# A change to a kernel

A Trainium2 kernel in Tile for eight cores. Each change is traced through the code before it is run; then its result is given, and at the end why.

## The inputs

From the reference program:

~~~python
D_MODEL = 2048
BATCH = 1
SEQ = 256
DEPTH = 1
ATTN_WIDTH = D_MODEL // 2
CONV_WIDTH = D_MODEL - ATTN_WIDTH
D_MIX = ATTN_WIDTH + CONV_WIDTH
DIFF_HEAD_DIM = 64
N_DIFF_HEADS = ATTN_WIDTH // (2 * DIFF_HEAD_DIM)
CONV_KERNEL = 31
Q_BLOCK = 128
PEER_HEADS = 8
PEER_KEYS = 128
N_EXPERTS = PEER_KEYS * PEER_KEYS
PEER_TOPK = 16
PEER_KEY_DIM = 256
PEER_TOK_BLOCK = 64
EPS = 1e-6
IN_COLS = 3 * ATTN_WIDTH + 2 * CONV_WIDTH
kernel_name = "hybrid_diffattn_conformer_peer_block"
_drawn_inputs = setup_float32
def setup_float32(seed: int = 0) -> dict:
    key = jax.random.key(0)
    ks = jax.random.split(key, 24)
    D = D_MODEL
    f32 = jnp.float32
    nrm = lambda k, shape, s: jax.random.normal(k, shape, f32) * s
    gain = lambda k, shape: 1.0 + nrm(k, shape, 0.05)
    return {
        "x": nrm(ks[0], (BATCH, SEQ, D), 1.0),
        "c": nrm(ks[1], (BATCH, D), 1.0),
        "w_ada": nrm(ks[2], (DEPTH, D, 6 * D), 0.2 * D ** -0.5),
        "b_ada": nrm(ks[3], (DEPTH, 6 * D), 0.01),
        "g_pre_mix": gain(ks[4], (DEPTH, D)),
        "g_post_mix": gain(ks[5], (DEPTH, D)),
        "g_pre_ffn": gain(ks[6], (DEPTH, D)),
        "g_post_ffn": gain(ks[7], (DEPTH, D)),
        "w_in": nrm(ks[8], (DEPTH, D, IN_COLS), D ** -0.5),
        "lambda_q1": nrm(ks[9], (DEPTH, DIFF_HEAD_DIM), 0.1),
        "lambda_k1": nrm(ks[10], (DEPTH, DIFF_HEAD_DIM), 0.1),
        "lambda_q2": nrm(ks[11], (DEPTH, DIFF_HEAD_DIM), 0.1),
        "lambda_k2": nrm(ks[12], (DEPTH, DIFF_HEAD_DIM), 0.1),
        "g_subln": gain(ks[13], (DEPTH, 2 * DIFF_HEAD_DIM)),
        "conv_w": nrm(ks[14], (DEPTH, CONV_KERNEL, CONV_WIDTH), CONV_KERNEL ** -0.5),
        "conv_b": nrm(ks[15], (DEPTH, CONV_WIDTH), 0.01),
        "conv_ln_g": gain(ks[16], (DEPTH, CONV_WIDTH)),
        "conv_ln_b": nrm(ks[17], (DEPTH, CONV_WIDTH), 0.01),
        "w_out": nrm(ks[18], (DEPTH, D_MIX, D), D_MIX ** -0.5),
        "peer_wq": nrm(ks[19], (DEPTH, D, PEER_HEADS * PEER_KEY_DIM), D ** -0.5),
        "peer_k1": nrm(ks[20], (DEPTH, PEER_KEYS, PEER_KEY_DIM // 2), (PEER_KEY_DIM // 2) ** -0.5),
        "peer_k2": nrm(ks[21], (DEPTH, PEER_KEYS, PEER_KEY_DIM // 2), (PEER_KEY_DIM // 2) ** -0.5),
        "peer_u": nrm(ks[22], (DEPTH, N_EXPERTS, D), D ** -0.5),
        "peer_v": nrm(ks[23], (DEPTH, N_EXPERTS, D), (PEER_HEADS * PEER_TOPK) ** -0.5),
    }
def setup_float32(seed=0):
    import zlib
    import numpy as np
    out = dict(_drawn_inputs(seed))
    spreads = {}
    factors = {'g_pre_mix': 3.672,
     'g_post_mix': 4.355,
     'g_post_ffn': 8.0,
     'lambda_q1': 8.0,
     'lambda_k1': 8.0,
     'lambda_k2': 31.777,
     'g_subln': 5.113,
     'conv_b': 8.0,
     'conv_ln_g': 5.733,
     'conv_ln_b': 8.0,
     'lambda_q2': 2.778}
    for name, (base, spread) in spreads.items():
        noise = np.random.default_rng([zlib.crc32(name.encode()), seed]).standard_normal(out[name].shape)
        drawn = base * np.exp(spread * noise) if base else spread * noise
        out[name] = __import__('jax').numpy.asarray(drawn.astype(out[name].dtype))
    for name, factor in factors.items():
        out[name] = (out[name] * factor).astype(out[name].dtype)
    return out
def setup_inputs():
    return {k: jnp.asarray(v).astype(jnp.bfloat16) for k, v in setup_float32(0).items()}
~~~

## The kernel

This version passes the check below. Parts that the changes do not touch are left out, as marked.

~~~python
import contextlib
import numpy as np
from concourse import bass, mybir
F32 = mybir.dt.float32
BF = mybir.dt.bfloat16
U32 = mybir.dt.uint32
ACT = mybir.ActivationFunctionType
ALU = mybir.AluOpType
AX = mybir.AxisListType
GROUPS = [list(range(8))]
EPS = 1e-6
LAMBDA_INIT = 0.8 - 0.6 * 1.0
NV = 9
NT = 20
U_EARLY, U_MID = 3, 12
CORES = ("core_a", "core_b", "hbm")
TT = range(2)
def input_shard_spec():
    last2 = (None, CORES)
    return {
        "w_ada": (None, CORES, None),
        "c": last2,
        "g_post_mix": last2,
        "g_pre_ffn": last2,
        "g_post_ffn": last2,
        "conv_w": (None, None, CORES),
        "conv_b": last2,
        "conv_ln_g": last2,
        "conv_ln_b": last2,
        "w_out": (None, None, CORES),
        "peer_wq": (None, None, CORES),
        "peer_u": (None, CORES, None),
        "peer_v": (None, CORES, None),
    }
class Exchange:
    def __init__(self, tc, outs):
        self.ctx = tc.collective(replica_groups=GROUPS, shared_outs=outs, sems=len(outs))
        self.cc = self.ctx.__enter__()
        self.n = 0
    def send(self, out, in_, pattern, form="repeat"):
        sem = self.cc.sems[self.n]
        self.n += 1
        inc = self.cc.remote_dma_broadcast_einops(out, in_, remote_sem=sem, **{form: pattern})
        self.cc.wait_inc(sem, inc, acquire=[out])
    def close(self):
        self.ctx.__exit__(None, None, None)
def kernel(tc, ins, outs):
# ... lines 48 to 50 left out
    bulk = []
    def pace(ins_, depth=2, after=None):
        if len(bulk) >= depth:
            tc.add_manual_dep(ins_.ins, bulk[-depth].ins.name, dep, reason="pace")
        if after is not None:
            tc.add_manual_dep(ins_.ins, after.ins.name, dep, reason="keep the queue clear for an exchange")
        bulk.append(ins_)
    def bulk_load(out, in_, depth=2, after=None):
        pace(sp.dma_start(out=out, in_=in_), depth, after)
    with contextlib.ExitStack() as st:
        K = st.enter_context(tc.sbuf_pool(name="keep", bufs=1))
        W = st.enter_context(tc.sbuf_pool(name="work", bufs=1))
        PS = st.enter_context(tc.psum_pool(name="ps", bufs=2))
        st.enter_context(tc.manual_schedule())
        def u4(shape, dt, name):
            return K.tile(list(shape), dt, name=name, tag="u4", bufs=16)
        def v4(shape, dt, name):
            return K.tile(list(shape), dt, name=name, tag="v4", bufs=NV)
        def o4(shape, dt, name):
            return K.tile(list(shape), dt, name=name, tag="o4", bufs=4)
        def w1(name, shape=(128, 256), dt=F32):
            return W.tile(list(shape), dt, name=name, tag="w1", bufs=10)
        def w2(name, shape=(128, 2, 256), dt=F32):
            return W.tile(list(shape), dt, name=name, tag="w2", bufs=5)
        def small(name, n=2, dt=F32):
            return K.tile([128, n], dt, name=name)
        def psum(tag, shape=(128, 512), dt=F32):
            return PS.tile(list(shape), dt, name=tag, bufs={"tr": 2, "mm": 4, "gg": 2}[tag])
        ident_f = K.tile([128, 128], F32, name="ident_f")
# ... lines 80 to 82 left out
        rowsA = K.tile([128, 128], BF, name="rowsA")
        rowsB = K.tile([128, 128], BF, name="rowsB")
        v.memset(rowsA[:], 0.0)
        v.memset(rowsB[:], 0.0)
        r128 = lambda ap: ap.rearrange("o (r q) -> (o r) q", q=128)
        ada_v = ins["w_ada"][0].rearrange("(k p) n -> p k n", p=128)
        def ada_load(i, start):
            pair = []
            for k in range(2):
                a = v4([128, 2048], BF, "ada")
                start(out=a[:], in_=ada_v[:, k, 2048 * i : 2048 * (i + 1)])
                pair.append(a)
            return pair
        adaA = [ada_load(i, sp.dma_start) for i in range(2)]
        s.dma_start(out=rowsA[48:50, :], in_=r128(ins["c"][:, :]))
        s.dma_start(out=rowsA[0:32, :], in_=r128(ins["b_ada"][:, 0:4096]))
        s.dma_start(out=rowsA[32:48, :], in_=r128(ins["g_pre_mix"][:, :]))
        x_nat = [u4([128, 2048], BF, "x_nat") for _ in TT]
        for tt in TT:
            sp.dma_start(out=x_nat[tt][:], in_=ins["x"][0, 128 * tt : 128 * tt + 128, :])
        pid = sp.partition_id()
# ... lines 104 to 111 left out
        ident_b = K.tile([128, 128], BF, name="ident_b")
        v.tensor_copy(ident_b[:], ident_f[:])
        ones_f = K.tile([128, 128], F32, name="ones_f")
        v.memset(ones_f[:], 1.0)
        brow = K.tile([1, 4], F32, name="brow")
        v.memset(brow[:], 0.0)
        upad = W.tile([128, 286], F32, name="upad")
        v.memset(upad[:, 0:30], 0.0)
        uhl = W.tile([128, 2, 288], BF, name="uhl")
        v.memset(uhl[:, :, 0:30], 0.0)
        def rsqrt(out, in_, scale, tmp):
            v.tensor_scalar(tmp, in_, scale, EPS, ALU.mult, ALU.add)
            s.activation(tmp, tmp, ACT.Sqrt)
            v.reciprocal(out, tmp)
        def rsqrt_newton(out, in_, scale, tmp):
            v.tensor_scalar(in_, in_, scale, EPS, ALU.mult, ALU.add)
            v.tensor_scalar(out.bitcast(U32), in_.bitcast(U32), 1, None, ALU.logical_shift_right)
            v.tensor_scalar(out.bitcast(U32), out.bitcast(U32), -1.0, float(0x5F3759DF), ALU.mult, ALU.add)
            for _ in range(3):
                v.tensor_tensor(tmp, out, out, ALU.mult)
                v.scalar_tensor_tensor(tmp, tmp, -0.5, in_, ALU.mult, ALU.mult)
                v.scalar_tensor_tensor(out, tmp, 1.5, out, ALU.add, ALU.mult)
        def bcast(cols, ps):
            for i, c_ in enumerate(cols):
                pe.matmul(ps[:, 128 * i : 128 * i + 128], c_.to_broadcast([128, 128]), ident_f[:], start=True, stop=True)
            return ps
        tp = psum("tr", (128, 128), BF)
        pe.transpose(tp[:], rowsA[:], ident_b[:])
        vecA = K.tile([128, 64], F32, name="vecA")
        v.tensor_copy(vecA[:], tp[:, 0:64])
        sig = small("sig")
        s.activation(sig[:], vecA[:, 48:50], ACT.Tanh, scale=0.5)
        v.tensor_scalar(sig[:], sig[:], 0.5, 0.5, ALU.mult, ALU.add)
        cs = small("cs")
        v.tensor_tensor(cs[:], sig[:], vecA[:, 48:50], ALU.mult)
        chl = K.tile([128, 2, 2], BF, name="chl")
        v.tensor_copy(chl[:, :, 0], cs[:])
        v.tensor_tensor(chl[:, :, 1], cs[:], chl[:, :, 0], ALU.subtract)
        def ada_mm(ps, cb0, a):
            for cb in range(16):
                for k in range(2):
                    pe.matmul(ps[:, cb0 + cb, :], a[k][:, 128 * cb : 128 * cb + 128], chl[:, k, :],
                              start=(k == 0), stop=(k == 1))
        mp1 = psum("mm", (128, 32, 2))
        ada_mm(mp1, 0, adaA[0])
        ada_mm(mp1, 16, adaA[1])
        m1p = small("m1p", 32)
        m1r = v.tensor_reduce(m1p[:], mp1[:], AX.X, ALU.add)
        m1g = K.tile([128, 8, 32], F32, name="m1g")
        ex = Exchange(tc, [m1g[:]])
        ex.send(m1g[:], m1p[:], "R p f -> S p R f")
        ex.close()
        win = {}
        win_v = ins["w_in"][0].rearrange("(k p) n -> p k n", p=128)
        for j in (4, 3, 0, 1, 2):
            win[j] = v4([128, 16, 128], BF, "win")
            bulk_load(win[j][:], win_v[:, :, bass.ds(pid * 128 + 1024 * j, 128)], after=m1r)
        g.dma_start(out=rowsB[39:41, :], in_=r128(ins["g_post_ffn"][:, :]))
        g.dma_start(
            out=rowsB[41:49, :],
# ... lines 172 to 174 left out
        lamv = K.tile([1, 4, 64], BF, name="lamv")
# ... lines 176 to 181 left out
        ssx = small("ssx")
        for tt in TT:
            junk = K.tile([128, 2048], BF, name="junk", tag="h2")
            s.activation(junk[:], x_nat[tt][:], ACT.Square, accum_out=ssx[:, tt : tt + 1])
        xT = [u4([128, 8, 256], BF, "xT") for _ in range(2)]
        def x_transpose(q):
            tp = psum("tr", (128, 4, 256), BF)
            for i in range(4):
                for tt in TT:
                    pe.transpose(tp[:, i, 128 * tt : 128 * tt + 128],
                                 x_nat[tt][:, 128 * (4 * q + i) : 128 * (4 * q + i + 1)], ident_b[:])
            v.tensor_copy(xT[q // 2][:, 4 * (q % 2) : 4 * (q % 2) + 4, :], tp[:])
        x_transpose(0)
        x_transpose(1)
# ... lines 196 to 198 left out
        gs = small("gs", 16)
        v.scalar_tensor_tensor(gs[:], mod1[:, 16:32], 1.0, vecA[:, 32:48], ALU.add, ALU.mult)
        hh = K.tile([128, 16, 2, 258], BF, name="hh", tag="b16")
        v.tensor_copy(hh[:, :, 0, 256], mod1[:, 0:16])
        v.tensor_tensor(hh[:, :, 0, 257], mod1[:, 0:16], hh[:, :, 0, 256], ALU.subtract)
        x_transpose(2)
        x_transpose(3)
        xd = lambda d: xT[d // 8][:, d % 8, :]
        for d in range(16):
            if d % 4 == 3:
                g.tensor_scalar(hh[:, d, 0, 0:256], xd(d), gs[:, d : d + 1], None, ALU.mult)
            else:
                s.activation(hh[:, d, 0, 0:256], xd(d), ACT.Copy, scale=gs[:, d : d + 1])
            v.scalar_tensor_tensor(hh[:, d, 1, 0:256], xd(d), gs[:, d : d + 1], hh[:, d, 0, 0:256], ALU.mult, ALU.subtract)
        rx, rtmp = small("rx"), small("rtmp")
        ssq = small("ssq")
        v.tensor_copy(ssq[:], ssx[:])
        rsqrt_newton(rx[:], ssq[:], 1.0 / 2048, rtmp[:])
        rel = K.tile([128, 384], F32, name="rel")
        ks = [slice(0, 128), slice(128, 384)]
        for tt in TT:
# ... lines 220 to 231 left out
        x_own = K.tile([128, 2, 256], BF, name="x_own")
# ... lines 233 to 236 left out
        k12 = K.tile([128, 2, 128], BF, name="k12")
        sp.dma_start(out=k12[:, 0, :], in_=ins["peer_k1"][0])
        sp.dma_start(out=k12[:, 1, :], in_=ins["peer_k2"][0])
        UT = {}
        uv = ins["peer_u"][0]
        def u_load(b):
            UT[b] = u4([128, 16, 128], BF, "ut")
            pace(sp.dma_start_transpose(out=UT[b][:], in_=uv[128 * b : 128 * b + 128, :]))
        for b in range(U_EARLY):
            u_load(b)
        def w256(name):
            out = []
            for i in range(2):
                w_ = v4([128, 8, 256], BF, name)
                bulk_load(w_[:], ins[name][0, 1024 * i : 1024 * i + 1024, :].rearrange("(k p) n -> p k n", p=128))
                out.append(w_)
            return out
        def proj_t(j):
            ps = psum("mm", (128, 258))
            for d in range(16):
                pe.matmul(ps[:], win[j][:, d, :], hh[:, d, 0, :], start=(d == 0), stop=False, skip_group_check=True)
                pe.matmul(ps[:, 0:256], win[j][:, d, :], hh[:, d, 1, 0:256], start=False, stop=(d == 15), skip_group_check=True)
            return ps
        def evac(ps, name):
            b_ = W.tile([128, 1], F32, name="pb", bufs=5)
            v.tensor_reduce(b_[:], ps[:, 256:258], AX.X, ALU.add)
            t_ = w1(name)
            v.tensor_tensor(t_[:], ps[:, 0:256], rb[:], ALU.mult)
            return t_, b_
        gate_ps = proj_t(4)
        rbp = bcast([rx[:, 0:1], rx[:, 1:2]], psum("gg", (128, 256)))
        rb = K.tile([128, 256], F32, name="rb")
        s.copy(rb[:], rbp[:])
        tp = psum("tr", (128, 128), BF)
        pe.transpose(tp[:], rowsB[:], ident_b[:])
        vec = K.tile([128, 64], F32, name="vec")
# ... lines 273 to 283 left out
        v.tensor_scalar(gt_[:], gt_[:], 0.5, 0.5, ALU.mult, ALU.add)
        a_ps = proj_t(3)
        at_, ab_ = evac(a_ps, "at_")
        v.scalar_tensor_tensor(upad[:, 30:286], at_[:], ab_[:], gt_[:], ALU.add, ALU.mult)
# ... lines 288 to 308 left out
        qT = qt_
        s.activation(qT[:], qt_[:], ACT.Identity, bias=qb_[:])
        k_ps = proj_t(1)
        yc = w2("yc")
        v.tensor_tensor(yc[:, 0, :], cps[:], last[0][:], ALU.add)
        s.activation(yc[:, 1, :], yc[:, 0, :], ACT.Square)
        ps = psum("gg", (128, 4))
        for tt in TT:
# ... lines 317 to 320 left out
        csg = K.tile([128, 8, 4], F32, name="csg")
# ... lines 322 to 325 left out
        m2g = K.tile([128, 8, 6], F32, name="m2g")
        xsg = K.tile([128, 8, 6], F32, name="xsg")
        h2 = K.tile([128, 2, 8, 2, 256], BF, name="h2", tag="h2")
        ex = Exchange(tc, [csg[:], yg[1, 0][:], yg[1, 1][:], m2g[:], yg[0, 0][:], yg[0, 1][:], xsg[:], h2[:, 0], h2[:, 1]])
        ex.send(csg[:], cst[:], "R p f -> S p R f")
        wout = w256("w_out")
        ada2 = [ada_load(i + 2, bulk_load) for i in range(2)]
        lp = K.tile([1, 2, 64], F32, name="lp")
        v.tensor_tensor(lp[:], lamv[:, 0:4:2, :], lamv[:, 1:4:2, :], ALU.mult)
        ls = K.tile([1, 2], F32, name="ls")
        v.tensor_reduce(ls[:], lp[:], AX.X, ALU.add)
        s.activation(ls[:], ls[:], ACT.Exp)
        v.tensor_scalar(brow[:, 0:1], ls[:, 0:1], ls[:, 1:2], LAMBDA_INIT, ALU.subtract, ALU.add)
        ps = psum("tr", (128, 4))
        pe.matmul(ps[:], ones_f[0:1, :], brow[:], start=True, stop=True)
        core = small("core", 4)
        v.tensor_copy(core[:], ps[:])
        neg_lam = small("neg_lam", 1)
        v.tensor_scalar(neg_lam[:], core[:, 0:1], -1.0, None, ALU.mult)
        gsub = small("gsub", 1)
        v.tensor_scalar(gsub[:], vec[:, 34:35], 1.0 - LAMBDA_INIT, None, ALU.mult)
        v.tensor_scalar(rel[:], rel[:], core[:, 1:2], None, ALU.mult)
        kt_, kb_ = evac(k_ps, "kt_")
        kT = kt_
        s.activation(kT[:], kt_[:], ACT.Identity, bias=kb_[:])
        sps = [psum("gg", (128, 384)), psum("mm", (128, 384))]
        v_ps = proj_t(2)
        for m in range(2):
            for tt in TT:
                pe.matmul(sps[m][:, ks[tt]], qT[64 * m : 64 * m + 64, 128 * tt : 128 * tt + 128],
                          kT[64 * m : 64 * m + 64, 0 : 128 * (tt + 1)], start=True, stop=True)
        sc = [w2("sc", (128, 384)) for _ in range(2)]
        mx, z_ = K.tile([128, 2, 2], F32, name="mx"), K.tile([128, 2, 2], F32, name="z_")
        for m in range(2):
            v.scalar_tensor_tensor(sc[m][:], sps[m][:], 0.125, rel[:], ALU.mult, ALU.add)
        for m in range(2):
            for tt in TT:
                v.tensor_reduce(mx[:, tt, m : m + 1], sc[m][:, ks[tt]], AX.X, ALU.max, negate=True)
        for m in range(2):
            for tt in TT:
                s.activation(sc[m][:, ks[tt]], sc[m][:, ks[tt]], ACT.Exp, bias=mx[:, tt, m : m + 1], accum_out=z_[:, tt, m : m + 1])
        vt_, vb_ = evac(v_ps, "vt_")
        s.activation(vt_[:], vt_[:], ACT.Identity, bias=vb_[:])
        ct = K.tile([128, 2, 2], F32, name="ct")
        v.tensor_reduce(ct[:].rearrange("p a b -> p (a b)"), csg[:].rearrange("p r f -> p f r"), AX.X, ALU.add)
        mean = small("mean")
        v.tensor_scalar(mean[:], ct[:, :, 0], 1.0 / 1024, None, ALU.mult)
        var = small("var")
        v.tensor_tensor(var[:], mean[:], mean[:], ALU.mult)
        v.scalar_tensor_tensor(var[:], ct[:, :, 1], 1.0 / 1024, var[:], ALU.mult, ALU.subtract)
        crs = small("crs")
        rsqrt_newton(crs[:], var[:], 1.0, rtmp[:])
        nmr = small("nmr")
        v.scalar_tensor_tensor(nmr[:], mean[:], -1.0, crs[:], ALU.mult, ALU.mult)
        b12 = psum("mm", (128, 2, 256))
        bcast([crs[:, 0:1], crs[:, 1:2]], b12[:, 0, :])
        bcast([nmr[:, 0:1], nmr[:, 1:2]], b12[:, 1, :])
        tp = psum("tr", (128, 2, 128))
        for tt in TT:
            pe.transpose(tp[:, tt, :], vt_[:, 128 * tt : 128 * tt + 128], ident_f[:])
        vv = w1("vv", (128, 2, 128))
        s.copy(vv[:], tp[:])
        yn = w1("yn")
        v.tensor_tensor(yn[:], yc[:, 0, :], b12[:, 0, :], ALU.mult)
        v.tensor_tensor(yn[:], yn[:], b12[:, 1, :], ALU.add)
# ... lines 391 to 395 left out
        yhl = {k: K.tile([128, 256], BF, name=f"yhl{k[0]}{k[1]}") for k in yg}
        def send_y(src, y):
            v.tensor_copy(yhl[src, 0][:], y)
            ex.send(yg[src, 0][:], yhl[src, 0][:], "R p t -> S p R t")
            v.tensor_tensor(yhl[src, 1][:], y, yhl[src, 0][:], ALU.subtract)
            ex.send(yg[src, 1][:], yhl[src, 1][:], "R p t -> S p R t")
        send_y(1, ys[:])
        dummy = K.tile([1, 1], F32, name="dummy")
# ... lines 404 to 406 left out
        for tt in TT:
            v.tensor_scalar(sc[0][:, ks[tt]], sc[0][:, ks[tt]], z_[:, tt, 0:1], None, ALU.mult)
        for tt in TT:
            v.scalar_tensor_tensor(sc[0][:, ks[tt]], sc[1][:, ks[tt]], z_[:, tt, 1:2], sc[0][:, ks[tt]], ALU.mult, ALU.add)
        tp = psum("tr", (128, 3, 128))
        for i in range(3):
            pe.transpose(tp[:, i, :], sc[0][:, 128 * i : 128 * i + 128], ident_f[:])
        aT = W.tile([128, 3, 128], F32, name="aT")
# ... lines 415 to 418 left out
        for tt in TT:
            for kb in range(tt + 1):
                pe.matmul(op[:, tt, :], aT[:, tt + kb, :], vv[:, kb, :], start=(kb == 0), stop=(kb == tt))
        ada_mm(mp2, 16, ada2[1])
        ada2.append(ada_load(4, bulk_load))
        wq = w256("peer_wq")
        so, ro, to = small("so"), small("ro"), small("to")
        jo = w1("jo", (128, 2, 128))
        for tt in TT:
            s.activation(jo[:, tt, :], op[:, tt, :], ACT.Square, accum_out=so[:, tt : tt + 1])
        rsqrt(ro[:], so[:], 1.0 / 128, to[:])
        on = w1("on", (128, 2, 128))
        tp = psum("tr", (128, 2, 128))
        for tt in TT:
# ... lines 433 to 436 left out
        def m2_cols(out, ps, q):
            v.tensor_reduce(out, ps[:, 16 * q : 16 * q + 16, :].rearrange("p (s j) h -> p s j h", j=2), AX.X, ALU.add)
        send_y(0, ya[:])
        ada_mm(mp2, 32, ada2[2])
        m2p = K.tile([128, 8, 6], F32, name="m2p")
        for q in range(3):
            m2_cols(m2p[:, :, 2 * q : 2 * q + 2], mp2, q)
        ex.n, n_m2 = 3, ex.n
        ex.send(m2g[:], m2p[:], "R p S f -> S p R f", "rearrange")
        ex.n = 6
        tp = psum("tr", (128, 2, 128), BF)
        pe.transpose(tp[:, 0, :], k12[:, 0, :], ident_b[:])
        pe.transpose(tp[:, 1, :], k12[:, 1, :], ident_b[:])
        keyT = K.tile([128, 2, 128], F32, name="keyT")
        s.copy(keyT[:], tp[:])
        mo = K.tile([128, 3, 2], F32, name="mo")
# ... lines 453 to 456 left out
        gs2 = small("gs2")
        v.scalar_tensor_tensor(gs2[:], mo[:, 2, :], 1.0, vec[:, 37:39], ALU.add, ALU.mult)
        mx_ps = [psum("mm", (128, 256)) for _ in TT]
        def out_mm(src, hl, tt):
            for r in range(8):
                pe.matmul(mx_ps[tt][:], yg[src, hl][:, r, 128 * tt : 128 * tt + 128], wout[src][:, r, :],
                          start=(src == 1 and r + hl == 0), stop=(src == 0 and r + hl == 8))
        for hl in range(2):
# ... lines 465 to 467 left out
        cmb = K.tile([128, 256], F32, name="cmb")
        s.copy(cmb[:], cmp_[:])
        for tt in TT:
            out_mm(0, 0, tt)
        for tt in TT:
            out_mm(0, 1, tt)
        mt = w2("mt")
        xst = K.tile([128, 2, 3], F32, name="xst")
        for tt in TT:
# ... lines 477 to 482 left out
        xs = K.tile([128, 2, 3], F32, name="xs")
        v.tensor_reduce(xs[:].rearrange("p a b -> p (a b)"), xsg[:].rearrange("p r f -> p f r"), AX.X, ALU.add)
        rm, t1, r1 = small("rm"), small("t1"), small("r1")
        rsqrt(rm[:], xs[:, :, 0], 1.0 / 2048, rtmp[:])
        v.tensor_tensor(t1[:], rm[:], xs[:, :, 2], ALU.mult)
        v.scalar_tensor_tensor(t1[:], xs[:, :, 1], 2.0, t1[:], ALU.mult, ALU.add)
        v.tensor_tensor(t1[:], t1[:], rm[:], ALU.mult)
        v.tensor_tensor(t1[:], t1[:], ssx[:], ALU.add)
        rsqrt(r1[:], t1[:], 1.0 / 2048, rtmp[:])
        x1, h2n = w2("x1"), w2("h2n")
        tp = psum("gg", (128, 2, 256))
        for tt in TT:
            v.scalar_tensor_tensor(x1[:, tt, :], mt[:, tt, :], rm[:, tt : tt + 1], x_own[:, tt, :], ALU.mult, ALU.add)
        for tt in TT:
            v.tensor_scalar(h2n[:, tt, :], x1[:, tt, :], r1[:, tt : tt + 1], None, ALU.mult)
            for j in range(2):
                pe.transpose(tp[:, j, 128 * tt : 128 * tt + 128], h2n[:, tt, 128 * j : 128 * j + 128], ident_f[:])
        h2o = [K.tile([128, 2, 256], BF, name=f"h2o{hl}") for hl in range(2)]
        h32 = w2("h32")
        for j in range(2):
            s.activation(h2o[0][:, j, :], tp[:, j, :], ACT.Identity, scale=gs2[:, j : j + 1], bias=mo[:, 1, j : j + 1])
            v.tensor_scalar(h32[:, j, :], tp[:, j, :], gs2[:, j : j + 1], mo[:, 1, j : j + 1], ALU.mult, ALU.add)
# ... lines 505 to 509 left out
        x1n = K.tile([128, 2, 256], BF, name="x1n")
        s.copy(x1n[:], x1[:])
        for b in range(U_EARLY, U_MID):
            u_load(b)
        qp = [psum("mm", (128, 256)) for _ in range(2)]
        for hl in range(2):
# ... lines 516 to 522 left out
        ga = K.tile([128, 2, 16, 256], BF, name="ga", tag="b16")
        ge, act = ga[:, 0], ga[:, 1]
        def u_matmul(b):
            ps = psum("mm", (128, 256))
            for d in range(16):
                pe.matmul(ps[:], UT[b][:, d, :], h2[:, 0, d // 2, d % 2, :], start=(d == 0), stop=(d == 15))
            s.activation(ge[:, b, :], ps[:], ACT.Gelu)
        def top16(jobs):
            for vals, idx, src, tmp in jobs:
                v.max(vals[:, 0:8], src)
            for vals, idx, src, tmp in jobs:
                v.match_replace(tmp, vals[:, 0:8], src, -1e30)
            for vals, idx, src, tmp in jobs:
                v.max(vals[:, 8:16], tmp)
            for vals, idx, src, tmp in jobs:
                v.max_index(idx[:, 0:8], vals[:, 0:8], src)
            for vals, idx, src, tmp in jobs:
                v.max_index(idx[:, 8:16], vals[:, 8:16], tmp)
        tv = K.tile([128, 2, 3, 16], F32, name="tv")
        ti = K.tile([128, 2, 3, 16], U32, name="ti")
        jobs = []
        for tt in TT:
# ... lines 545 to 554 left out
        for tt in TT:
# ... lines 556 to 559 left out
        et = K.tile([128, 2, 16], F32, name="et")
        en = K.tile([128, 2, 16], F32, name="en")
# ... lines 562 to 564 left out
        pi = K.tile([128, 2, 2, 16], U32, name="pi")
        pf = K.tile([128, 2, 2, 16], F32, name="pf")
        tf = K.tile([128, 2, 2, 16], F32, name="tf")
# ... lines 568 to 572 left out
        for tt in TT:
# ... lines 574 to 576 left out
        rt = K.tile([128, 2, 3, 16], BF, name="rt")
        for tt in TT:
# ... lines 579 to 588 left out
        rta = K.tile([128, 8, 2, 3, 16], BF, name="rta")
        ex = Exchange(tc, [rta[:]])
# ... lines 591 to 600 left out
        rtb = K.tile([128, 2, 3, 8, 16], BF, name="rtb")
        for tt in TT:
            v.tensor_copy(rtb[:, tt], rta[:, :, tt].rearrange("p h f k -> p f h k"))
        slp = psum("gg", (128, 2, 3, 16))
        for tt in TT:
            for f in range(3):
                pe.matmul(slp[:, tt, f, :], rtb[:, tt, f].rearrange("p h k -> p (h k)"), sel[:], start=True, stop=True)
        sl = K.tile([128, 2, 3, 16], BF, name="sl")
        v.tensor_copy(sl[:], slp[:])
        gr = [K.tile([128, 8, 16, 16], BF, name=f"gr{tt}") for tt in TT]
        ex = Exchange(tc, [t_[:] for t_ in gr])
        for tt in TT:
# ... lines 613 to 634 left out
        V = {}
        vvw = ins["peer_v"][0].rearrange("(b p) d -> p b d", p=128)
        for b in range(16):
            V[b] = (v4 if b < NV else u4)([128, 2048], BF, "V")
            bulk_load(V[b][:], vvw[:, b, :])
# ... lines 640 to 643 left out
        m3p = K.tile([128, 8, 2], F32, name="m3p")
# ... lines 645 to 648 left out
        m3g = K.tile([128, 8, 2], F32, name="m3g")
        x1a = [u4([128, 8, 256], BF, "x1a") for _ in TT]
        ffr = [u4([128, 8, 256], BF, "ffr") for _ in TT]
        fia2 = K.tile([128, 2, 8, 129], F32, name="fia2", tag="h2")
        ex = Exchange(tc, [m3g[:], x1a[0][:], x1a[1][:], ffr[0][:], fia2[:, 0], ffr[1][:], fia2[:, 1]])
        ex.send(m3g[:], m3p[:], "R p S f -> S p R f", "rearrange")
        for tt in TT:
            ex.send(x1a[tt][:], x1n[:, tt, :], "R p d -> S p R d")
        def gate_act(tt, b0, n):
            bs, ts = slice(b0, b0 + n), slice(128 * tt, 128 * tt + 128)
            v.tensor_tensor(act[:, bs, ts].rearrange("p b (r t) -> p b r t", r=8),
                            ge[:, bs, ts].rearrange("p b (r t) -> p b r t", r=8),
                            gr[tt][:, :, bs, :].rearrange("p r b t -> p b r t"), ALU.mult)
        ffp = [u4([128, 8, 256], BF, "ffp") for _ in TT]
        def v_out(tt, dc, ps):
            for i, copy in enumerate((s.copy, v.tensor_copy)):
                copy(ffp[tt][:, 2 * dc + i, :], ps[:, 256 * i : 256 * i + 256])
        def v_mm(tt, dc, b, ps):
            pe.matmul(ps[:], act[:, b, 128 * tt : 128 * tt + 128], V[b][:, 512 * dc : 512 * dc + 512], start=(b == 0), stop=(b == 15))
        for tt in TT:
# ... lines 669 to 682 left out
        def v_dc(tt, dc, tag):
            ps = psum(tag, (128, 512))
            for b in range(16):
                v_mm(tt, dc, b, ps)
            v_out(tt, dc, ps)
        def reduce_ff(tt):
            fp = psum("tr", (128, 256))
            for r in range(8):
                pe.matmul(fp[:], ident_b[:], ffr[tt][:, r, :], start=(r == 0), stop=(r == 7))
            fin = K.tile([128, 129], F32, name=f"fin{tt}")
            jf = w1("jf")
            s.activation(jf[:], fp[:], ACT.Square, accum_out=fin[:, 128:129])
            v.tensor_tensor(fin[:, 0:128].bitcast(BF), fp[:], cfb[:], ALU.mult)
            ex.send(fia2[:, tt], fin[:], "R p f -> S p R f")
        def finish(tt):
            fia = fia2[:, tt]
            sf, rf = small(f"sf{tt}", 1), small(f"rf{tt}", 1)
            v.tensor_reduce(sf[:], fia[:, :, 128:129].rearrange("p r o -> p (r o)"), AX.X, ALU.add)
            rsqrt(rf[:], sf[:], 1.0 / 2048, rtmp[:, tt : tt + 1])
            oo = u4([128, 8, 256], BF, "oo")
            for h in range(2):
                hs = slice(4 * h, 4 * h + 4)
                v.scalar_tensor_tensor(oo[:, hs], fia[:, hs, 0:128].bitcast(BF), rf[:], x1a[tt][:, hs], ALU.mult, ALU.add)
                sp.dma_start(out=outs[0][0, 128 * tt : 128 * tt + 128, 1024 * h : 1024 * h + 1024],
                             in_=oo[:, hs].rearrange("p a b -> p (a b)"))
        v_dc(1, 0, "gg")
        cfp = bcast([cf[:, 0:1], cf[:, 1:2]], psum("tr", (128, 256)))
        cfb = K.tile([128, 256], F32, name="cfb")
# ... lines 711 to 721 left out
~~~

## The check

Each version is built for the chip and then run in the instruction-level simulator with its race detector on. The run must end, and the outputs must be finite and agree with the reference within bounds. A version can fail by a data race, a semaphore race, a deadlock, NaN or inf, wrong values, a read of memory that it has not written, or a refusal by the build. The simulator fills memory that was never written with NaN and refuses most reads of bytes that still belong to an earlier tile. Tile gives a tile its slot at its first write; tiles of one tag take their slots in the order in which the code first writes them, while other ready work may be reordered; a deadlock over slots is found when the kernel is built. The race detector takes semaphore waits and drains, with what follows from them, as order. Queue order serves between TensorE's matmuls and transposes, except in the row-tile case below; on another engine it does not order a compute instruction's write after an earlier compute instruction's read, whatever the distance. It also counts as data races, when nothing orders them, two engines on one PSUM bank and 32-partition quadrant, reads included; two matmuls from different row tiles of one tiling mode into one bank and quadrant; and two Pool instructions in which different Q7 cores both read or both write the same 16 partitions, the cores being counted from each operand's start partition. A wait on an engine's compute instruction covers its earlier compute instructions. Most reads of SBUF or PSUM bytes last written under another tensor's name are refused, padding included.

## Change 1, to the kernel above

~~~diff
--- before.py
+++ after.py
@@ -10,9 +10,9 @@
 GROUPS = [list(range(8))]
 EPS = 1e-6
 LAMBDA_INIT = 0.8 - 0.6 * 1.0
-NV = 9
 NT = 20
-U_EARLY, U_MID = 3, 12
+U_MID = 9
+V_EARLY = 8
 CORES = ("core_a", "core_b", "hbm")
 TT = range(2)
 def input_shard_spec():
@@ -65,7 +65,7 @@
         def u4(shape, dt, name):
             return K.tile(list(shape), dt, name=name, tag="u4", bufs=16)
         def v4(shape, dt, name):
-            return K.tile(list(shape), dt, name=name, tag="v4", bufs=NV)
+            return K.tile(list(shape), dt, name=name, tag="v4", bufs=9)
         def o4(shape, dt, name):
             return K.tile(list(shape), dt, name=name, tag="o4", bufs=4)
         def w1(name, shape=(128, 256), dt=F32):
@@ -80,6 +80,10 @@
         g.memset(ident_f[:], 0.0)
         g.affine_select(out=ident_f[:], in_=ident_f[:], pattern=[[-1, 128]], compare_op=ALU.not_equal,
                         fill=1.0, base=0, channel_multiplier=1)
+        m1g = K.tile([128, 8, 32], F32, name="m1g")
+        ex = Exchange(tc, [m1g[:]])
+        rowsC = K.tile([2, 128], BF, name="rowsC")
+        s.dma_start(out=rowsC[:], in_=ins["c"].rearrange("o (r q) -> (o r) q", q=128))
         rowsA = K.tile([128, 128], BF, name="rowsA")
         rowsB = K.tile([128, 128], BF, name="rowsB")
         v.memset(rowsA[:], 0.0)
@@ -94,7 +98,6 @@
                 pair.append(a)
             return pair
         adaA = [ada_load(i, sp.dma_start) for i in range(2)]
-        s.dma_start(out=rowsA[48:50, :], in_=r128(ins["c"][:, :]))
         s.dma_start(out=rowsA[0:32, :], in_=r128(ins["b_ada"][:, 0:4096]))
         s.dma_start(out=rowsA[32:48, :], in_=r128(ins["g_pre_mix"][:, :]))
         x_nat = [u4([128, 2048], BF, "x_nat") for _ in TT]
@@ -124,26 +127,26 @@
             s.activation(tmp, tmp, ACT.Sqrt)
             v.reciprocal(out, tmp)
         def rsqrt_newton(out, in_, scale, tmp):
-            v.tensor_scalar(in_, in_, scale, EPS, ALU.mult, ALU.add)
-            v.tensor_scalar(out.bitcast(U32), in_.bitcast(U32), 1, None, ALU.logical_shift_right)
-            v.tensor_scalar(out.bitcast(U32), out.bitcast(U32), -1.0, float(0x5F3759DF), ALU.mult, ALU.add)
+            yield v.tensor_scalar(in_, in_, scale, EPS, ALU.mult, ALU.add)
+            yield v.tensor_scalar(out.bitcast(U32), in_.bitcast(U32), 1, None, ALU.logical_shift_right)
+            yield v.tensor_scalar(out.bitcast(U32), out.bitcast(U32), -1.0, float(0x5F3759DF), ALU.mult, ALU.add)
             for _ in range(3):
-                v.tensor_tensor(tmp, out, out, ALU.mult)
-                v.scalar_tensor_tensor(tmp, tmp, -0.5, in_, ALU.mult, ALU.mult)
-                v.scalar_tensor_tensor(out, tmp, 1.5, out, ALU.add, ALU.mult)
+                yield v.tensor_tensor(tmp, out, out, ALU.mult)
+                yield v.scalar_tensor_tensor(tmp, tmp, -0.5, in_, ALU.mult, ALU.mult)
+                yield v.scalar_tensor_tensor(out, tmp, 1.5, out, ALU.add, ALU.mult)
         def bcast(cols, ps):
             for i, c_ in enumerate(cols):
                 pe.matmul(ps[:, 128 * i : 128 * i + 128], c_.to_broadcast([128, 128]), ident_f[:], start=True, stop=True)
             return ps
-        tp = psum("tr", (128, 128), BF)
-        pe.transpose(tp[:], rowsA[:], ident_b[:])
-        vecA = K.tile([128, 64], F32, name="vecA")
-        v.tensor_copy(vecA[:], tp[:, 0:64])
+        tp = psum("tr", (128, 2), BF)
+        pe.transpose(tp[:], rowsC[:], ident_b[0:2, 0:2])
+        cT = small("cT")
+        v.tensor_copy(cT[:], tp[:])
         sig = small("sig")
-        s.activation(sig[:], vecA[:, 48:50], ACT.Tanh, scale=0.5)
+        s.activation(sig[:], cT[:], ACT.Tanh, scale=0.5)
         v.tensor_scalar(sig[:], sig[:], 0.5, 0.5, ALU.mult, ALU.add)
         cs = small("cs")
-        v.tensor_tensor(cs[:], sig[:], vecA[:, 48:50], ALU.mult)
+        v.tensor_tensor(cs[:], sig[:], cT[:], ALU.mult)
         chl = K.tile([128, 2, 2], BF, name="chl")
         v.tensor_copy(chl[:, :, 0], cs[:])
         v.tensor_tensor(chl[:, :, 1], cs[:], chl[:, :, 0], ALU.subtract)
@@ -154,18 +157,21 @@
                               start=(k == 0), stop=(k == 1))
         mp1 = psum("mm", (128, 32, 2))
         ada_mm(mp1, 0, adaA[0])
+        tp = psum("tr", (128, 128), BF)
+        pe.transpose(tp[:], rowsA[:], ident_b[:])
+        vecA = K.tile([128, 64], F32, name="vecA")
+        v.tensor_copy(vecA[:], tp[:, 0:64])
         ada_mm(mp1, 16, adaA[1])
         m1p = small("m1p", 32)
         m1r = v.tensor_reduce(m1p[:], mp1[:], AX.X, ALU.add)
-        m1g = K.tile([128, 8, 32], F32, name="m1g")
-        ex = Exchange(tc, [m1g[:]])
         ex.send(m1g[:], m1p[:], "R p f -> S p R f")
         ex.close()
         win = {}
         win_v = ins["w_in"][0].rearrange("(k p) n -> p k n", p=128)
         for j in (4, 3, 0, 1, 2):
             win[j] = v4([128, 16, 128], BF, "win")
-            bulk_load(win[j][:], win_v[:, :, bass.ds(pid * 128 + 1024 * j, 128)], after=m1r)
+            for k in range(0, 16, 8):
+                bulk_load(win[j][:, k : k + 8], win_v[:, k : k + 8, bass.ds(pid * 128 + 1024 * j, 128)], after=m1r if bulk else None)
         g.dma_start(out=rowsB[39:41, :], in_=r128(ins["g_post_ffn"][:, :]))
         g.dma_start(
             out=rowsB[41:49, :],
@@ -184,36 +190,37 @@
             junk = K.tile([128, 2048], BF, name="junk", tag="h2")
             s.activation(junk[:], x_nat[tt][:], ACT.Square, accum_out=ssx[:, tt : tt + 1])
         xT = [u4([128, 8, 256], BF, "xT") for _ in range(2)]
-        def x_transpose(q):
+        def x_transpose(q, copy):
             tp = psum("tr", (128, 4, 256), BF)
             for i in range(4):
                 for tt in TT:
                     pe.transpose(tp[:, i, 128 * tt : 128 * tt + 128],
                                  x_nat[tt][:, 128 * (4 * q + i) : 128 * (4 * q + i + 1)], ident_b[:])
-            v.tensor_copy(xT[q // 2][:, 4 * (q % 2) : 4 * (q % 2) + 4, :], tp[:])
-        x_transpose(0)
-        x_transpose(1)
+            copy(xT[q // 2][:, 4 * (q % 2) : 4 * (q % 2) + 4, :], tp[:])
+        x_transpose(0, v.tensor_copy)
         mod1 = small("mod1", 32)
         v.tensor_reduce(mod1[:], m1g[:].rearrange("p r f -> p f r"), AX.X, ALU.add)
         v.tensor_tensor(mod1[:], mod1[:], vecA[:, 0:32], ALU.add)
         gs = small("gs", 16)
         v.scalar_tensor_tensor(gs[:], mod1[:, 16:32], 1.0, vecA[:, 32:48], ALU.add, ALU.mult)
+        x_transpose(1, v.tensor_copy)
         hh = K.tile([128, 16, 2, 258], BF, name="hh", tag="b16")
         v.tensor_copy(hh[:, :, 0, 256], mod1[:, 0:16])
         v.tensor_tensor(hh[:, :, 0, 257], mod1[:, 0:16], hh[:, :, 0, 256], ALU.subtract)
-        x_transpose(2)
-        x_transpose(3)
+        x_transpose(2, s.copy)
+        x_transpose(3, v.tensor_copy)
         xd = lambda d: xT[d // 8][:, d % 8, :]
+        rx, rtmp = small("rx"), small("rtmp")
+        ssq = small("ssq")
+        v.tensor_copy(ssq[:], ssx[:])
+        newton = rsqrt_newton(rx[:], ssq[:], 1.0 / 2048, rtmp[:])
         for d in range(16):
+            next(newton, None)
             if d % 4 == 3:
                 g.tensor_scalar(hh[:, d, 0, 0:256], xd(d), gs[:, d : d + 1], None, ALU.mult)
             else:
                 s.activation(hh[:, d, 0, 0:256], xd(d), ACT.Copy, scale=gs[:, d : d + 1])
             v.scalar_tensor_tensor(hh[:, d, 1, 0:256], xd(d), gs[:, d : d + 1], hh[:, d, 0, 0:256], ALU.mult, ALU.subtract)
-        rx, rtmp = small("rx"), small("rtmp")
-        ssq = small("ssq")
-        v.tensor_copy(ssq[:], ssx[:])
-        rsqrt_newton(rx[:], ssq[:], 1.0 / 2048, rtmp[:])
         rel = K.tile([128, 384], F32, name="rel")
         ks = [slice(0, 128), slice(128, 384)]
         for tt in TT:
@@ -237,13 +244,14 @@
         k12 = K.tile([128, 2, 128], BF, name="k12")
         sp.dma_start(out=k12[:, 0, :], in_=ins["peer_k1"][0])
         sp.dma_start(out=k12[:, 1, :], in_=ins["peer_k2"][0])
-        UT = {}
-        uv = ins["peer_u"][0]
+        UT, V = {}, {}
+        uv, vvw = ins["peer_u"][0], ins["peer_v"][0]
         def u_load(b):
             UT[b] = u4([128, 16, 128], BF, "ut")
             pace(sp.dma_start_transpose(out=UT[b][:], in_=uv[128 * b : 128 * b + 128, :]))
-        for b in range(U_EARLY):
-            u_load(b)
+        def v_load(b, **kw):
+            V[b] = (u4 if 5 <= b < 11 else v4)([128, 2048], BF, "V")
+            bulk_load(V[b][:], vvw[128 * b : 128 * b + 128, :], **kw)
         def w256(name):
             out = []
             for i in range(2):
@@ -251,9 +259,11 @@
                 bulk_load(w_[:], ins[name][0, 1024 * i : 1024 * i + 1024, :].rearrange("(k p) n -> p k n", p=128))
                 out.append(w_)
             return out
-        def proj_t(j):
-            ps = psum("mm", (128, 258))
-            for d in range(16):
+        wout = w256("w_out")
+        ada2 = [ada_load(2, bulk_load)]
+        def proj_t(j, ps=None, ds=range(16)):
+            ps = ps or psum("mm", (128, 258))
+            for d in ds:
                 pe.matmul(ps[:], win[j][:, d, :], hh[:, d, 0, :], start=(d == 0), stop=False, skip_group_check=True)
                 pe.matmul(ps[:, 0:256], win[j][:, d, :], hh[:, d, 1, 0:256], start=False, stop=(d == 15), skip_group_check=True)
             return ps
@@ -283,6 +293,21 @@
                 v.tensor_scalar(dg[j // 16][:, j % 16, :], ident_b[:], vec[:, j : j + 1], None, ALU.mult)
         v.tensor_scalar(gt_[:], gt_[:], 0.5, 0.5, ALU.mult, ALU.add)
         a_ps = proj_t(3)
+        lp = K.tile([1, 2, 64], F32, name="lp")
+        v.tensor_tensor(lp[:], lamv[:, 0:4:2, :], lamv[:, 1:4:2, :], ALU.mult)
+        ls = K.tile([1, 2], F32, name="ls")
+        v.tensor_reduce(ls[:], lp[:], AX.X, ALU.add)
+        s.activation(ls[:], ls[:], ACT.Exp)
+        v.tensor_scalar(brow[:, 0:1], ls[:, 0:1], ls[:, 1:2], LAMBDA_INIT, ALU.subtract, ALU.add)
+        ps = psum("tr", (128, 4))
+        pe.matmul(ps[:], ones_f[0:1, :], brow[:], start=True, stop=True)
+        core = small("core", 4)
+        v.tensor_copy(core[:], ps[:])
+        neg_lam = small("neg_lam", 1)
+        v.tensor_scalar(neg_lam[:], core[:, 0:1], -1.0, None, ALU.mult)
+        gsub = small("gsub", 1)
+        v.tensor_scalar(gsub[:], vec[:, 34:35], 1.0 - LAMBDA_INIT, None, ALU.mult)
+        v.tensor_scalar(rel[:], rel[:], core[:, 1:2], None, ALU.mult)
         at_, ab_ = evac(a_ps, "at_")
         v.scalar_tensor_tensor(upad[:, 30:286], at_[:], ab_[:], gt_[:], ALU.add, ALU.mult)
         v.tensor_copy(uhl[:, 0, 30:286], upad[:, 30:286])
@@ -308,7 +333,7 @@
         qt_, qb_ = evac(q_ps, "qt_")
         qT = qt_
         s.activation(qT[:], qt_[:], ACT.Identity, bias=qb_[:])
-        k_ps = proj_t(1)
+        k_ps = proj_t(1, ds=range(7))
         yc = w2("yc")
         v.tensor_tensor(yc[:, 0, :], cps[:], last[0][:], ALU.add)
         s.activation(yc[:, 1, :], yc[:, 0, :], ACT.Square)
@@ -318,6 +343,7 @@
                 pe.matmul(ps[:, 2 * tt + i : 2 * tt + i + 1], yc[:, i, 128 * tt : 128 * tt + 128], ones_f[:, 0:1], start=True, stop=True)
         cst = small("cst", 4)
         v.tensor_copy(cst[:], ps[:])
+        proj_t(1, k_ps, range(7, 16))
         csg = K.tile([128, 8, 4], F32, name="csg")
         yg = {}
         for src in (1, 0):
@@ -328,66 +354,53 @@
         h2 = K.tile([128, 2, 8, 2, 256], BF, name="h2", tag="h2")
         ex = Exchange(tc, [csg[:], yg[1, 0][:], yg[1, 1][:], m2g[:], yg[0, 0][:], yg[0, 1][:], xsg[:], h2[:, 0], h2[:, 1]])
         ex.send(csg[:], cst[:], "R p f -> S p R f")
-        wout = w256("w_out")
-        ada2 = [ada_load(i + 2, bulk_load) for i in range(2)]
-        lp = K.tile([1, 2, 64], F32, name="lp")
-        v.tensor_tensor(lp[:], lamv[:, 0:4:2, :], lamv[:, 1:4:2, :], ALU.mult)
-        ls = K.tile([1, 2], F32, name="ls")
-        v.tensor_reduce(ls[:], lp[:], AX.X, ALU.add)
-        s.activation(ls[:], ls[:], ACT.Exp)
-        v.tensor_scalar(brow[:, 0:1], ls[:, 0:1], ls[:, 1:2], LAMBDA_INIT, ALU.subtract, ALU.add)
-        ps = psum("tr", (128, 4))
-        pe.matmul(ps[:], ones_f[0:1, :], brow[:], start=True, stop=True)
-        core = small("core", 4)
-        v.tensor_copy(core[:], ps[:])
-        neg_lam = small("neg_lam", 1)
-        v.tensor_scalar(neg_lam[:], core[:, 0:1], -1.0, None, ALU.mult)
-        gsub = small("gsub", 1)
-        v.tensor_scalar(gsub[:], vec[:, 34:35], 1.0 - LAMBDA_INIT, None, ALU.mult)
-        v.tensor_scalar(rel[:], rel[:], core[:, 1:2], None, ALU.mult)
         kt_, kb_ = evac(k_ps, "kt_")
         kT = kt_
         s.activation(kT[:], kt_[:], ACT.Identity, bias=kb_[:])
         sps = [psum("gg", (128, 384)), psum("mm", (128, 384))]
-        v_ps = proj_t(2)
+        v_ps = proj_t(2, ds=range(5))
         for m in range(2):
             for tt in TT:
                 pe.matmul(sps[m][:, ks[tt]], qT[64 * m : 64 * m + 64, 128 * tt : 128 * tt + 128],
                           kT[64 * m : 64 * m + 64, 0 : 128 * (tt + 1)], start=True, stop=True)
-        sc = [w2("sc", (128, 384)) for _ in range(2)]
-        mx, z_ = K.tile([128, 2, 2], F32, name="mx"), K.tile([128, 2, 2], F32, name="z_")
-        for m in range(2):
-            v.scalar_tensor_tensor(sc[m][:], sps[m][:], 0.125, rel[:], ALU.mult, ALU.add)
-        for m in range(2):
-            for tt in TT:
-                v.tensor_reduce(mx[:, tt, m : m + 1], sc[m][:, ks[tt]], AX.X, ALU.max, negate=True)
-        for m in range(2):
-            for tt in TT:
-                s.activation(sc[m][:, ks[tt]], sc[m][:, ks[tt]], ACT.Exp, bias=mx[:, tt, m : m + 1], accum_out=z_[:, tt, m : m + 1])
-        vt_, vb_ = evac(v_ps, "vt_")
-        s.activation(vt_[:], vt_[:], ACT.Identity, bias=vb_[:])
+        proj_t(2, v_ps, range(5, 16))
         ct = K.tile([128, 2, 2], F32, name="ct")
-        v.tensor_reduce(ct[:].rearrange("p a b -> p (a b)"), csg[:].rearrange("p r f -> p f r"), AX.X, ALU.add)
+        cr = v.tensor_reduce(ct[:].rearrange("p a b -> p (a b)"), csg[:].rearrange("p r f -> p f r"), AX.X, ALU.add)
         mean = small("mean")
         v.tensor_scalar(mean[:], ct[:, :, 0], 1.0 / 1024, None, ALU.mult)
         var = small("var")
         v.tensor_tensor(var[:], mean[:], mean[:], ALU.mult)
         v.scalar_tensor_tensor(var[:], ct[:, :, 1], 1.0 / 1024, var[:], ALU.mult, ALU.subtract)
         crs = small("crs")
-        rsqrt_newton(crs[:], var[:], 1.0, rtmp[:])
+        newton = rsqrt_newton(crs[:], var[:], 1.0, rtmp[:])
+        sc = [w2("sc", (128, 384)) for _ in range(2)]
+        mx, z_ = K.tile([128, 2, 2], F32, name="mx"), K.tile([128, 2, 2], F32, name="z_")
+        for m in range(2):
+            next(newton)
+            v.scalar_tensor_tensor(sc[m][:], sps[m][:], 0.125, rel[:], ALU.mult, ALU.add)
+        for m in range(2):
+            for tt in TT:
+                next(newton)
+                v.tensor_reduce(mx[:, tt, m : m + 1], sc[m][:, ks[tt]], AX.X, ALU.max, negate=True)
+        for _ in newton:
+            pass
+        for m in range(2):
+            for tt in TT:
+                s.activation(sc[m][:, ks[tt]], sc[m][:, ks[tt]], ACT.Exp, bias=mx[:, tt, m : m + 1], accum_out=z_[:, tt, m : m + 1])
         nmr = small("nmr")
         v.scalar_tensor_tensor(nmr[:], mean[:], -1.0, crs[:], ALU.mult, ALU.mult)
         b12 = psum("mm", (128, 2, 256))
         bcast([crs[:, 0:1], crs[:, 1:2]], b12[:, 0, :])
         bcast([nmr[:, 0:1], nmr[:, 1:2]], b12[:, 1, :])
+        yn = w1("yn")
+        v.tensor_tensor(yn[:], yc[:, 0, :], b12[:, 0, :], ALU.mult)
+        vt_, vb_ = evac(v_ps, "vt_")
+        v.tensor_tensor(yn[:], yn[:], b12[:, 1, :], ALU.add)
+        s.activation(vt_[:], vt_[:], ACT.Identity, bias=vb_[:])
         tp = psum("tr", (128, 2, 128))
         for tt in TT:
             pe.transpose(tp[:, tt, :], vt_[:, 128 * tt : 128 * tt + 128], ident_f[:])
         vv = w1("vv", (128, 2, 128))
-        s.copy(vv[:], tp[:])
-        yn = w1("yn")
-        v.tensor_tensor(yn[:], yc[:, 0, :], b12[:, 0, :], ALU.mult)
-        v.tensor_tensor(yn[:], yn[:], b12[:, 1, :], ALU.add)
         v.tensor_scalar(yn[:], yn[:], vec[:, 32:33], vec[:, 33:34], ALU.mult, ALU.add)
         ys = w1("ys")
         s.activation(ys[:], yn[:], ACT.Tanh, scale=0.5)
@@ -400,6 +413,7 @@
             v.tensor_tensor(yhl[src, 1][:], y, yhl[src, 0][:], ALU.subtract)
             ex.send(yg[src, 1][:], yhl[src, 1][:], "R p t -> S p R t")
         send_y(1, ys[:])
+        s.copy(vv[:], tp[:])
         dummy = K.tile([1, 1], F32, name="dummy")
         s.activation(dummy[:], ones_f[0:1, 0:1], ACT.Sqrt)
         v.reciprocal(z_[:].rearrange("p a b -> p (a b)"), z_[:].rearrange("p a b -> p (a b)"))
@@ -419,9 +433,11 @@
         for tt in TT:
             for kb in range(tt + 1):
                 pe.matmul(op[:, tt, :], aT[:, tt + kb, :], vv[:, kb, :], start=(kb == 0), stop=(kb == tt))
+        ada2 += [ada_load(i, bulk_load) for i in (3, 4)]
+        wq = w256("peer_wq")
         ada_mm(mp2, 16, ada2[1])
-        ada2.append(ada_load(4, bulk_load))
-        wq = w256("peer_wq")
+        for b in range(V_EARLY):
+            v_load(b)
         so, ro, to = small("so"), small("ro"), small("to")
         jo = w1("jo", (128, 2, 128))
         for tt in TT:
@@ -468,9 +484,8 @@
         cmb = K.tile([128, 256], F32, name="cmb")
         s.copy(cmb[:], cmp_[:])
         for tt in TT:
-            out_mm(0, 0, tt)
-        for tt in TT:
-            out_mm(0, 1, tt)
+            for hl in range(2):
+                out_mm(0, hl, tt)
         mt = w2("mt")
         xst = K.tile([128, 2, 3], F32, name="xst")
         for tt in TT:
@@ -484,24 +499,27 @@
         v.tensor_reduce(xs[:].rearrange("p a b -> p (a b)"), xsg[:].rearrange("p r f -> p f r"), AX.X, ALU.add)
         rm, t1, r1 = small("rm"), small("t1"), small("r1")
         rsqrt(rm[:], xs[:, :, 0], 1.0 / 2048, rtmp[:])
+        x1, h2n = w2("x1"), w2("h2n")
         v.tensor_tensor(t1[:], rm[:], xs[:, :, 2], ALU.mult)
+        v.scalar_tensor_tensor(x1[:, 0, :], mt[:, 0, :], rm[:, 0:1], x_own[:, 0, :], ALU.mult, ALU.add)
         v.scalar_tensor_tensor(t1[:], xs[:, :, 1], 2.0, t1[:], ALU.mult, ALU.add)
         v.tensor_tensor(t1[:], t1[:], rm[:], ALU.mult)
         v.tensor_tensor(t1[:], t1[:], ssx[:], ALU.add)
-        rsqrt(r1[:], t1[:], 1.0 / 2048, rtmp[:])
-        x1, h2n = w2("x1"), w2("h2n")
-        tp = psum("gg", (128, 2, 256))
-        for tt in TT:
-            v.scalar_tensor_tensor(x1[:, tt, :], mt[:, tt, :], rm[:, tt : tt + 1], x_own[:, tt, :], ALU.mult, ALU.add)
+        v.tensor_scalar(rtmp[:], t1[:], 1.0 / 2048, EPS, ALU.mult, ALU.add)
+        s.activation(rtmp[:], rtmp[:], ACT.Sqrt)
+        v.scalar_tensor_tensor(x1[:, 1, :], mt[:, 1, :], rm[:, 1:2], x_own[:, 1, :], ALU.mult, ALU.add)
+        v.reciprocal(r1[:], rtmp[:])
+        hps = [psum("gg", (128, 256)) for _ in range(2)]
         for tt in TT:
             v.tensor_scalar(h2n[:, tt, :], x1[:, tt, :], r1[:, tt : tt + 1], None, ALU.mult)
             for j in range(2):
-                pe.transpose(tp[:, j, 128 * tt : 128 * tt + 128], h2n[:, tt, 128 * j : 128 * j + 128], ident_f[:])
+                pe.transpose(hps[j][:, 128 * tt : 128 * tt + 128], h2n[:, tt, 128 * j : 128 * j + 128], ident_f[:])
         h2o = [K.tile([128, 2, 256], BF, name=f"h2o{hl}") for hl in range(2)]
         h32 = w2("h32")
         for j in range(2):
-            s.activation(h2o[0][:, j, :], tp[:, j, :], ACT.Identity, scale=gs2[:, j : j + 1], bias=mo[:, 1, j : j + 1])
-            v.tensor_scalar(h32[:, j, :], tp[:, j, :], gs2[:, j : j + 1], mo[:, 1, j : j + 1], ALU.mult, ALU.add)
+            s.activation(h2o[0][:, j, :], hps[j][:], ACT.Identity, scale=gs2[:, j : j + 1], bias=mo[:, 1, j : j + 1])
+        for j in (1, 0):
+            v.tensor_scalar(h32[:, j, :], hps[j][:], gs2[:, j : j + 1], mo[:, 1, j : j + 1], ALU.mult, ALU.add)
         ex.send(h2[:, 0], h2o[0][:], "R p j t -> S p R j t")
         v.tensor_tensor(h2o[1][:], h32[:], h2o[0][:], ALU.subtract)
         ex.send(h2[:, 1], h2o[1][:], "R p j t -> S p R j t")
@@ -509,7 +527,7 @@
         s.activation(dummy[:], ones_f[0:1, 0:1], ACT.Gelu)
         x1n = K.tile([128, 2, 256], BF, name="x1n")
         s.copy(x1n[:], x1[:])
-        for b in range(U_EARLY, U_MID):
+        for b in range(U_MID):
             u_load(b)
         qp = [psum("mm", (128, 256)) for _ in range(2)]
         for hl in range(2):
@@ -632,11 +650,8 @@
                     "R p S f -> S p R f", "rearrange")
         ex.close()
         ada3 = ada_load(5, bulk_load)
-        V = {}
-        vvw = ins["peer_v"][0].rearrange("(b p) d -> p b d", p=128)
-        for b in range(16):
-            V[b] = (v4 if b < NV else u4)([128, 2048], BF, "V")
-            bulk_load(V[b][:], vvw[:, b, :])
+        for b in range(V_EARLY, 16):
+            v_load(b)
         for b in range(11, 14):
             u_matmul(b)
         mp3 = psum("gg", (128, 16, 2))
@@ -702,7 +717,13 @@
             oo = u4([128, 8, 256], BF, "oo")
             for h in range(2):
                 hs = slice(4 * h, 4 * h + 4)
-                v.scalar_tensor_tensor(oo[:, hs], fia[:, hs, 0:128].bitcast(BF), rf[:], x1a[tt][:, hs], ALU.mult, ALU.add)
+                f = fia[:, hs, 0:128].bitcast(BF)
+                if h == 0:
+                    v.scalar_tensor_tensor(oo[:, hs], f, rf[:], x1a[tt][:, hs], ALU.mult, ALU.add)
+                    fs = w2("fs", (128, 4, 256), BF)
+                    s.activation(fs[:], fia[:, 4:8, 0:128].bitcast(BF), ACT.Copy, scale=rf[:])
+                else:
+                    v.tensor_tensor(oo[:, hs], fs[:], x1a[tt][:, hs], ALU.add)
                 sp.dma_start(out=outs[0][0, 128 * tt : 128 * tt + 128, 1024 * h : 1024 * h + 1024],
                              in_=oo[:, hs].rearrange("p a b -> p (a b)"))
         v_dc(1, 0, "gg")
~~~

### Trace

1. Hunks in diff order.
   - Constants: `NV` and `U_EARLY` go, `U_MID = 9`, `V_EARLY = 8`; tag "v4" keeps 9 slots as a literal.
   - `m1g` and its Exchange open early; new `rowsC` [2,128] is loaded from `c`, and the load into `rowsA[48:50]` goes.
   - `rsqrt_newton` becomes a generator; `cT` replaces `vecA[:, 48:50]`; the `rowsA` transpose moves between the two `ada_mm` calls.
   - `win` loads split into halves of 8, with `after` only when `bulk` is not empty.
   - `x_transpose` takes a copy function; the newton steps interleave with the `hh` loop.
   - Early `u_load`s go; `v_load` picks u4 for 5 <= b < 11, else v4. `wout` and `ada2[0]` load earlier.
   - The lambda block moves up; `proj_t(1)` and `proj_t(2)` are split; the softmax, newton, `yn`, `vt_` and `vv` lines are reordered.
   - `ada2` 3 and 4, `wq` and V 0..7 load near `ada_mm(mp2, 16, ...)`.
   - `out_mm` order changes; `x1` is interleaved; `tp` becomes two "gg" tiles `hps`; 9 UT loads come at once.
   - V 8..15 load after `ada3`; `finish` gains `fs` in tag w2.

2. Early part. Is the c path complete? `rowsC` has 2 partitions and both rows are loaded. `pe.transpose(tp[:], rowsC[:], ident_b[0:2, 0:2])` gives [128,2] in bf16, and `cT` copies exactly that. `ident_b` is written above it. `vecA[:, 48:50]` has no printed reader left, and `rowsA` was zeroed whole. `vecA` is written before `mod1` and `gs` read columns 0:48. The path is closed by `v.tensor_copy(cT[:], tp[:])`.

3. Are all generator steps run? There are 3 + 3*3 = 12 yields. The `hh` loop calls `next(newton, None)` 16 times: trips 0 to 11 run the 12 steps and trip 12 exhausts it, so `rx` is finished before `bcast([rx...])`. For `crs`: 2 trips, then 4 trips, make 6, and `for _ in newton: pass` runs the other 6 before `nmr`. `rtmp` is declared before the first use. Nothing is skipped.

4. `win` halves: k = 0 and 8, each `[:, k : k + 8]`, cover 16 blocks. The first DMA has no `after`, since `bulk` is empty; that argument only paces. The slots still come from first writes.

5. Split projections: `proj_t(1, ds=range(7))` issues start at d = 0, then `range(7, 16)` issues the stop at d = 15, in the same `k_ps`. Between them, PE writes `ps` in tag "gg", a different tile, and two live tiles never share a bank. A `start` clears bits only in its own bank, by the Trainium skill's PSUM page, so the partial sum stays. `ps = ps or psum(...)` receives a tile object; printed code does not show its truth value, and no verdict rests on that.

6. `finish`: `fs` is 4*256 bf16 = 2048 bytes, the same as a w2 tile of 2*256 fp32. It is written by ACT at h = 0 and read by DVE at h = 1; the name survives in the function's loop. `fia[:, 4:8, 0:128].bitcast(BF)` has 256 bf16 per row, matching. `hps`: two "gg" tiles with 2 bufs, each filled by 2 transposes and read by ACT and DVE. Any wait for an earlier "gg" tile is on a tile whose readers come earlier in the code. These shapes agree.

7. Tag v4, first writes in order, 9 slots.
   - `adaA` 4, `win` 5: all 9 taken.
   - `wout` 2 and `ada2[0]` 2: take the `adaA` slots after `m1r`'s matmuls.
   - `ada2[1]`, `ada2[2]`: 4 slots, from `win` tiles already projected.
   - `wq` 2: the last `win` slot, and one of `ada2[0]`'s after its matmuls (lines left out).
   - V0 takes the other. V1..V4 take those of `ada2[1]` and `ada2[2]` after `ada_mm(mp2, 16, ...)` and `ada_mm(mp2, 32, ...)`. Neither needs V.
   After this: `wout` 2, `wq` 2, V0..V4 5, total 9. So far it moves.

8. Tag u4, 16 slots: `yg` 4, V5, V6, V7, UT 0..8 make 4 + 3 + 9 = 16. Later UT tiles take the four `yg` slots and then slots freed by `u_matmul`. The loads of UT 9..15 are in lines left out. V8, V9, V10 come next, again from freed UT slots. V holds 6 of u4.

9. The end of v4: `ada3 = ada_load(5, bulk_load)` takes 2 slots, from `wout` or `wq`, after their matmuls. Then `for b in range(V_EARLY, 16): v_load(b)`: b = 8, 9, 10 go to u4; b = 11, 12, 13, 14, 15 go to v4. Which slots? Four came free from `wout` and `wq`; `ada3` uses two, V11 and V12 the other two. V13 and V14 take `ada3`'s after the `mp3` matmuls. Held now: V0, V1, V2, V3, V4, V11, V12, V13, V14, which is 9. V15 is a tenth.

10. Can one of the nine be released before V15 is written? In the version before the change, b < `NV` gave 9 v4 tiles and 7 u4 tiles; here the split is 10 and 6. A V tile is released only after its last reader. `v_mm` reads `V[b][:, 512 * dc : 512 * dc + 512]` and stops at `b == 15`; `v_dc(1, 0, "gg")` runs b = 0..15 for column block 0, after the loop in lines 669 to 682. The output for both tt needs all four dc, so V0 is still read for tt = 1 after a group that reads V15. Of V0..V4 and V11..V14, each is read in that `v_dc` call, and each is read again by any later column block.

11. Would PE get past V15? The loop over tt before `v_dc(1, 0, ...)` is partly left out, yet `ffp[0]` can only be evacuated after its `stop=(b == 15)` matmul. `tc.manual_schedule()` makes TensorE issue its matmuls in the order written, so a matmul on V15 holds back the later reads of V0 and the others. V15's DMA waits for a v4 slot, the slot waits for the last read of some V tile, and that read stands behind a matmul which needs V15. The cycle is closed. An extra u4 slot does not help: the expression ties b = 15 to v4.

12. Forecast: the early hunks are consistent on the printed lines. The fault that is certain on every schedule is the ten V tiles in nine v4 slots, all needed together. The slot cycle is expected to be found when the kernel is built, before any simulated value or race can appear.

Verdict before the run: it deadlocks (chance of passing: 4 in 100).

### Result

The version deadlocked.

~~~text
concourse.bass_interp.DeadlockException: Deadlock detected!
Tile V_1578 (needed by I-1579, InstDMACopy from kernel.py::59) is waiting for a slot of tag 'v4' of pool 'keep' (bufs=9); all of that tag's slots are held by V_1570, V_1572, V_1574, V_1576, V_879, V_881, V_883, V_885, V_887.
If the tiles on a line above must be live at the same time, raise bufs= for their tag or give some of them another tag.
Core 0, ins I-1794, InstMatmult from kernel.py::682 deadlocked waiting for instruction I-1579, InstDMACopy from kernel.py::59 to complete in instruction I-1794
Core 0, ins I-1795, InstMatmult from kernel.py::682 deadlocked waiting for instruction I-1579, InstDMACopy from kernel.py::59 to complete in instruction I-1795
Core 0, ins I-1795, InstMatmult from kernel.py::682 deadlocked waiting for instruction I-1794, InstMatmult from kernel.py::682 to start in instruction I-1795
Core 0, ins I-1796, InstMatmult from kernel.py::682 deadlocked waiting for instruction I-1795, InstMatmult from kernel.py::682 to start in instruction I-1796
Core 0, ins I-1798, InstTensorCopy from kernel.py::680 deadlocked waiting for instruction I-1794, InstMatmult from kernel.py::682 to complete in instruction I-1798
Core 0, ins I-1799, InstTensorCopy from kernel.py::680 deadlocked waiting for instruction I-1798, InstTensorCopy from kernel.py::680 to complete in instruction I-1799
Core 0, ins I-1799, InstTensorCopy from kernel.py::680 deadlocked waiting for instruction I-1794, InstMat
~~~

## Trying a fix

Steps 9 to 11 found this: `V_1578` is V15; its holders are V11 to V14 (`V_1570` to `V_1576`) and V0 to V4 (`V_879` to `V_887`). Matmul I-1794 waits for load I-1579. The message is cut. `b < 11` must become `b < 12`: nine v4 tiles, seven u4.

~~~diff
--- before.py
+++ after.py
@@ -251,5 +251,5 @@
             pace(sp.dma_start_transpose(out=UT[b][:], in_=uv[128 * b : 128 * b + 128, :]))
         def v_load(b, **kw):
-            V[b] = (u4 if 5 <= b < 11 else v4)([128, 2048], BF, "V")
+            V[b] = (u4 if 5 <= b < 12 else v4)([128, 2048], BF, "V")
             bulk_load(V[b][:], vvw[128 * b : 128 * b + 128, :], **kw)
         def w256(name):
~~~

V0 to V4 and V12 to V15 fill the nine v4 slots, the last two after the `mp3` matmuls. In u4, seven V tiles, UT14, UT15, `x1a`, `ffr` and `ffp` make 15 of 16, the V share of the passing version; V11 takes a slot of a consumed UT tile. No space is added. The early deadlock may hide a race in the reordered hunks or left-out lines, but the printed ones look consistent. Chance of passing: 83 in 100.

The patched version passed the check.

The pass confirms that one more V tile on u4 removes the cycle, with the rest of change 1 in place; no hunk was tested alone, and the patched version was not run on a chip. The patch cures the fault and gives up one v4 placement: V11's load now waits for a u4 slot in place of a v4 slot. Putting b = 15 on u4 instead would give the same split. That "V11 takes a slot of a consumed UT tile" is likely, since it leans on left-out UT loads and matmuls.

## Why change 1 failed

The deciding rule is the tile pool's: tiles of one tag share its `bufs` slots, and a slot passes on only after the last read of its tile. The message shows all nine slots held and V15 waiting for one. Before the change `b < NV` tied the split to the same `NV` that set `bufs` for v4, so the V tiles there could never outnumber the slots. The change wrote the range and the count as separate literals.

On a chip. The build stops while the instructions are being ordered, so no program exists and nothing reaches a chip.

The trace in hindsight. Steps 7, 9, 10 and 11 decided it and hold. Step 8 rests on left-out lines for the loads of UT 9..15, and step 7 on left-out `ada2[0]` matmuls; neither carries the verdict. Step 5 left open the truth value of a tile in `ps or psum(...)`; the patched version keeps that line and passes, so the doubt is settled for the check. The run of the patched version showed no second fault.

To carry over. When a change redistributes tiles that are all live together between two tags, count the tiles per tag over the whole index range against `bufs`, and check that every tile beyond that count can get a slot freed by reads that do not themselves wait, through data or engine order, for the load of that tile.
